# A change to a kernel

A Trainium2 kernel in raw Bass. Each change is traced through the code before it is run; then its result is given, and at the end why.

## The inputs

From the reference program:

~~~python
D_MODEL = 1024
BATCH = 1
SEQ = 512
DEPTH = 1
CHUNK = 64
N_LEFT_CHUNKS = 8
BAND = (N_LEFT_CHUNKS + 1) * CHUNK
ATT_HEADS = 8
ATT_HEAD_DIM = 64
D_ATT = ATT_HEADS * ATT_HEAD_DIM
D_CONV = D_MODEL // 2
CONV_WIDTH = 3
MAX_REL = 128
N_REL = 2 * MAX_REL + 1
EPS = 1e-6
NEG_BIG = -1e30
IN_SIZES = (D_ATT, D_ATT, D_ATT, D_ATT, D_CONV, D_CONV, D_CONV, D_CONV, D_MODEL, D_MODEL)
IN_COLS = sum(IN_SIZES)
IN_SPLITS = tuple(int(s) for s in np.cumsum(IN_SIZES)[:-1])
DEPTH_2 = 2
HEAD_DIM = 128
N_HEADS_A = 4
A_WIDTH = N_HEADS_A * HEAD_DIM
IDX_HEADS = 8
IDX_DIM = 64
IDX_TOPK_MAX = 256
N_HEADS_B = 4
GLA_DK = 64
GLA_DV = 128
GLA_GATE_RANK = 16
GLA_TAU = 16.0
B_WIDTH = N_HEADS_B * GLA_DV
N_HEADS_C = 8
C_WIDTH = N_HEADS_C * HEAD_DIM
SB_QBLOCK = 128
ROPE_THETA = 500000.0
ROPE_FRACTION = 4
D_FF = 4 * D_MODEL
N_EVEN = (DEPTH_2 + 1) // 2
N_ODD = DEPTH_2 // 2
AB_PROJ = sum(AB_SIZES)
_drawn_inputs = setup_inputs
def setup_inputs(seed=0):
    out = dict(first_inputs(seed))
    for name, value in second_inputs(seed + 1).items():
        if name != "x":
            out[name + "_2"] = value
    return out
def setup_inputs(seed=0):
    import zlib
    import numpy as np
    out = dict(_drawn_inputs(seed))
    spreads = {}
    factors = {'rel_bias': 4.642,
     'conv_b': 4.54,
     'gq_a_2': 8.0,
     'gk_a_2': 8.0,
     'b_gate_2': 2.978,
     'g_gla_2': 6.639,
     'gq_c_2': 8.0,
     'gk_c_2': 8.0}
    for name, (base, spread) in spreads.items():
        noise = np.random.default_rng([zlib.crc32(name.encode()), seed]).standard_normal(out[name].shape)
        drawn = base * np.exp(spread * noise) if base else spread * noise
        out[name] = __import__('jax').numpy.asarray(drawn.astype(out[name].dtype))
    for name, factor in factors.items():
        out[name] = (out[name] * factor).astype(out[name].dtype)
    return out
~~~

## The kernel

This version passes the check below. Parts that the changes do not touch are left out, as marked.

~~~python
from contextlib import ExitStack
import numpy as np
import concourse.bass as bass
from concourse import mybir
P = 128
S = 512
D = 1024
KC = D // P
NT = S // P
TW = 256
CH = 64
NCH = S // CH
# ... lines 13 to 17 left out
F = mybir.dt.float32
R = mybir.dt.float32r
# ... lines 20 to 44 left out
class Step:
# ... lines 46 to 50 left out
    def _at(self, base, per):
        return base if self.i is None else self.i * per + base
# ... lines 53 to 56 left out
    def tile_use(self, k):
        assert self.i is None or self.nt % 2 == 0
# ... lines 59 to 63 left out
class Tally:
    def __init__(self, eng, sem):
        self.eng, self.sem, self.done, self.k, self.i, self.per = eng, sem, 0, 0, None, 0
# ... lines 67 to 71 left out
    def step(self, ins):
        ins.then_inc(self.sem, 1)
        if self.i is None:
            self.done += 1
            self.eng.wait_ge(self.sem, self.done)
        else:
            self.k += 1
            self.eng.wait_ge(self.sem, self.i * self.per + (self.done + self.k))
def build(nc, xT, wst, par_d, wg_d, rb_d, small_d, swap_d, tab_d, out):
    with ExitStack() as ctx:
        def sb(name, shape, dt=F):
            return ctx.enter_context(nc.sbuf_tensor(name, shape, dt))
        def sem(name):
            return ctx.enter_context(nc.semaphore(name))
        raw = [sb(f"raw{s}", [P, KC, TW]) for s in range(2)]
        wh = [sb(f"wh{s}", [P, KC, TW], R) for s in range(2)]
        wl = [sb(f"wl{s}", [P, KC, TW], R) for s in range(2)]
        h = sb("h", [P, KC, S])
        nh = sb("nh", [P, KC, S], R)
        nl = sb("nl", [P, KC, S], R)
        ch = sb("ch", [P, KC, S], R)
        cl = sb("cl", [P, KC, S], R)
        mh, ml, oh, ol = ch, cl, nh, nl
        wide = sb("wide", [P, 16, S])
        tmp = sb("tmp", [P, 8, S])
        Sb = sb("Sb", [P, 1280])
        PT = sb("PT", [P, 1280])
        tabs = sb("tabs", [P, 4, S])
        sq = sb("sq", [P, 2, S])
        fb = sb("fb", [P, 2, S])
        extra = sb("extra", [P, 516])
        small = sb("small", [P, NSMALL])
        par = sb("par", [P, NPAR])
        wg = Sb[:, 1024:1280]
# ... lines 106 to 111 stand in the diff
        iw = sb("iw", [P, NT, 8])
        top8 = sb("top8", [P, 3, 8])
        ps = {b: ctx.enter_context(nc.psum_tensor(f"ps_{b}", [P, S], F))
              for b in ("G0", "G1", "C0", "C1", "C2", "AV", "ST", "SX")}
        ident = small[:, C_ID:C_ID + P]
        bias = tabs[:].rearrange("p a n -> p (a n)").rearrange("p (h n) -> p h n", h=8)
        nmax, ssum, rsum, eps_c, one_r = cols[:, 0:4], cols[:, 4:8], cols[:, 8:12], cols[:, 12:13], cols[:, 13:14]
        gq_scaled = cols[:, 14:15]
        rt = cols[:, 24:28]
# ... lines 121 to 126 stand in the diff
        raw_full = [sem(f"raw_full{s}") for s in range(2)]
        w_hi, w_lo = sem("w_hi"), sem("w_lo")
        done = {b: sem(f"done_{b}") for b in ps}
        moved = {b: sem(f"moved_{b}") for b in ps}
        consts_set, dve_set = sem("consts_set"), sem("dve_set")
        pool_step = sem("pool_step")
        dve_step, act_step = sem("dve_step"), sem("act_step")
        tanh_set, v_set = sem("tanh_set"), sem("v_set")
# ... lines 135 to 140 stand in the diff
        st_x, st_y, st_applied = sem("st_x"), sem("st_y"), sem("st_applied")
        n_f, n_hi, n_lo = sem("n_f"), sem("n_hi"), sem("n_lo")
        tables_in = sem("tables_in")
        rope_x, rope_c, rope_out, x_set = sem("rope_x"), sem("rope_c"), sem("rope_out"), sem("x_set")
        idx_acc = sem("idx_acc")
        g_log, g_scan, g_exp, g_prod, g_silu = (sem(n) for n in ("g_log", "g_scan", "g_exp", "g_prod", "g_silu"))
        sp_log, a_ready = sem("sp_log"), sem("a_ready")
        ob_lo = sem("ob_lo")
        stored = sem("stored")
        def passed(eng, sem_, n):
            eng.wait_ge(sem_, n + 1)
        use, count = {}, {}
        def book(bank, key):
            use[key] = (bank, count.get(bank, 0))
            count[bank] = count.get(bank, 0) + 1
        def book_scores(hd):
            for b in range(3):
                book(f"C{b}", ("score", hd, b))
        def book_turns(hd):
            for b in range(3):
                book(f"C{b}", ("turn", hd, b))
        MIX = (("C0", "C1", "C2"), ("ST", "SX", "AV"))
        MIX_Sb, MIX_PT = (Sb, SbB), (PT, PTB)
        MIX_MAX, MIX_SUM, MIX_REC = (nmax, cols[:, 32:36]), (ssum, cols[:, 36:40]), (rsum, cols[:, 40:44])
        def mix_use(i, bank, n):
            return i * (3 if bank == "AV" else 2) + (n + (bank == "SX"))
        IDX = [(t, hh) for t in (1, 2, 3) for hh in range(8)]
        book("SX", ("rt", 0))
        for i in range(4):
            for b in MIX[0] + MIX[1]:
                for n in range(3 if b == "AV" else 2):
                    assert b == "ST" or count.get(b, 0) == mix_use(i, b, n)
                    book(b, ("mix", i, b, n))
        book("AV", ("sum2",))
# ... lines 175 to 197 left out
        def book_group(prev, rope):
            for hd in (prev, prev + 1) if prev is not None else ():
# ... lines 200 to 204 left out
        for prev, rope in ((None, 5), (8, 9), (10, 0)):
            book_group(prev, rope)
        book("AV", ("rt", 4))
        for prev in (12, 14, 16, 18):
# ... lines 209 to 223 left out
        STAT, SQ = {}, {}
        nst = nsq = 0
        for key in ([("norm", 0), ("norm", 2), ("norm", 1)] + [("gla", p, j) for p in range(2) for j in range(2)]
                    + [("qk", n) for n in range(8)] + [("norm", 3), ("norm", 4)]
                    + [("qk", n) for n in range(8, 24)] + [("norm", 5)]):
            STAT[key], SQ[key] = nst, nsq
# ... lines 230 to 281 left out
        def _(pe):
            mm = nc.tensor.matmul
# ... lines 284 to 296 left out
            def three(o, ah, al, bh, bl, first, last):
                mm(o, ah, bh, start=first, stop=False)
                mm(o, ah, bl, start=False, stop=False)
                return mm(o, al, bh, start=False, stop=last)
            def project(st, k, tile, col, xh, xl, chunks=range(KC), xoff=0, each=None, end=False):
# ... lines 302 to 304 left out
                for c in chunks:
                    if each is not None:
# ... lines 307 to 311 left out
                o = take_block(st, k) if first else ps[f"G{st.bank(k)}"]
                s, col = st.slot(k // 2), k % 2 * P
                for c in chunks:
                    ins = three(o[:], wh[s][:, c, col:col + P], wl[s][:, c, col:col + P], xh[:, c, :], xl[:, c, :],
                                first and c == chunks[0], last and c == chunks[-1])
                if last:
                    give_block(ins, st, k)
            def project_v(st, k, tile, half, xh=mh, xl=ml, each=None):
                o = take_block(st, k)
                s = st.slot(tile)
                for a in range(2):
                    t = 2 * half + a
                    for c in range(KC):
                        if each is not None:
                            each(KC * a + c)
                        last = three(o[:, a * TW:(a + 1) * TW], xh[:, c, t * P:(t + 1) * P],
                                     xl[:, c, t * P:(t + 1) * P], wh[s][:, c, :],
                                     wl[s][:, c, :], c == 0, c == KC - 1)
                give_block(last, st, k)
            def norm_stat(n):
                pe.wait_ge(sq_added, ADD_OF[n] + (2 * KC if n == 2 else KC))
                if n == 2:
                    take(("sum2",))
                    mm(ps["AV"][:], ones[:], acc[1], start=True, stop=True).then_inc(done["AV"], 1)
                    pe.sem_inc(sq_used, 1)
                if n:
                    pe.wait_ge(st_applied, STAT[("norm", n)])
                mm(ps["ST"][:], ones[:], acc[0], start=True, stop=True).then_inc(sq_used, 1)
            def token_scales(n, r, at):
                take(("rt", n))
                pe.wait_ge(r_set, at)
                for t in range(NT):
                    last = mm(bank_of(("rt", n))[:, t:t + 1], r[:, t * P:(t + 1) * P], ones[:, 0:1] if n == 0 else ident[:, 0:1], start=True, stop=True)
                last.then_inc(done[use[("rt", n)][0]], 1)
# ... lines 346 to 351 stand in the diff
                before = hd >= 12
                for b in range(3):
                    take(("score", hd, b))
                for t in range(NT):
                    w = (t + 1) * P
                    last = mm(ps[f"C{CBANK[t]}"][:, COFF[t]:COFF[t] + w], q[rows, t * P:(t + 1) * P],
                              k[rows, 0:w], start=True, stop=not before)
                    if before:
                        last = mm(ps[f"C{CBANK[t]}"][:, COFF[t] + t * P:COFF[t] + w], ident_r[:], mask_r[:],
                                  start=False, stop=True)
                    if t:
                        last.then_inc(done[f"C{CBANK[t]}"], 1)
            def turns(hd, need):
                for b in range(3):
                    take(("turn", hd, b))
                for j in range(NT):
                    for t in range(j, NT):
                        if j == 0:
                            need(t)
                        last = nc.tensor.transpose(
                            ps[f"C{TBANK[j]}"][:, TBOFF[j] + (t - j) * P:TBOFF[j] + (t - j + 1) * P],
                            Sb[:, OFF[t] + j * P:OFF[t] + (j + 1) * P], ident)
                    if j != 2:
                        last.then_inc(done[f"C{TBANK[j]}"], 1)
            def weigh(v, rows, turned):
                for j in range(NT):
                    passed(pe, moved[f"C{TBANK[j]}"], turned(TBANK[j]))
                    last = mm(ps["AV"][rows, j * P:S], v(j), PT[:, TOFF[j]:TOFF[j] + (NT - j) * P],
                              start=j == 0, stop=j == NT - 1)
                return last
            for b in ps:
                pe.sem_inc(done[b], 1)
            pe.wait_ge(consts_set, 1)
# ... lines 385 to 409 left out
            with pe.Fori(0, 4) as i:
# ... lines 411 to 416 left out
                def sc():
# ... lines 418 to 422 left out
                    for t in range(NT):
                        w = (t + 1) * P
                        for a in range(2):
                            rows, b = slice(64 * a, 64 * a + 64), MIX[a][CBANK[t]]
                            ins = mm(ps[b][:, COFF[t]:COFF[t] + w], qs[rows, t * P:(t + 1) * P], ks[rows, 0:w],
# ... lines 428 to 442 left out
                def av():
                    passed(pe, moved["AV"], mix_use(i, "AV", 2))
                    pe.wait_ge(v_set, i * 2 + 2)
                    for j in range(NT):
                        for a in range(2):
                            b = MIX[a][TBANK[j]]
                            passed(pe, moved[b], mix_use(i, b, 2))
                            ins = mm(ps["AV"][64 * a:64 * a + 64, j * P:S], tmp[:, 2, j * P + 64 * a:j * P + 64 * a + 64],
# ... lines 451 to 489 left out
            def perm(r, x):
# ... lines 491 to 495 left out
                mm(ps["SX"][:], small[:, C_P:C_P + P], x, start=True, stop=True).then_inc(done["SX"], 1)
# ... lines 497 to 505 left out
            def index_score(n):
# ... lines 507 to 510 left out
                mm(bank_of(("idx", n))[:, 0:w], wide[rows, hh // 2, t * P:(t + 1) * P], wide[rows, 4, 0:w],
# ... lines 512 to 515 left out
            kdt = Sb[:, 0:S]
            for p in range(2):
                st = Step("gla", p)
                def gate_products(p):
# ... lines 520 to 528 left out
                    mm(ps["SX"][:], wg[32:48, p * P:(p + 1) * P], wide[32:48, 15, :],
# ... lines 530 to 532 left out
                for k in range(6):
# ... lines 534 to 554 left out
                    if k == 4:
# ... lines 556 to 558 left out
                        for c in range(NCH - 1):
# ... lines 560 to 563 left out
                            last = mm(bank_of(key)[:, col:col + 256],
# ... lines 565 to 568 left out
                        for a in range(2):
# ... lines 570 to 572 left out
                            for t in range(NT):
                                last = mm(bank_of(key)[:, t * P:(t + 1) * P], km[rows, t * P:(t + 1) * P],
# ... lines 575 to 579 left out
                for a in range(2):
# ... lines 581 to 586 left out
                    for t in range(NT):
                        last = mm(o[:, t * P:(t + 1) * P], vg[:, t, a * P:(a + 1) * P],
                                  PT[:, a * S + t * P:a * S + (t + 1) * P], start=t == 0, stop=False,
                                  skip_group_check=True)
                    for c in range(1, NCH):
                        last = mm(o[:, c * CH:(c + 1) * CH],
# ... lines 593 to 597 left out
            def attention_group(name, g, hd, prev, rope, qk0, need, set_sem, set_at, each0=None, ahead=None):
# ... lines 599 to 626 left out
                if prev is not None:
# ... lines 628 to 632 left out
                if hd is None:
# ... lines 634 to 638 left out
                    project_some(so_, 0, oh, ol, standing, True, False)
                    do_turns(0)
                    project_some(so_, 1, oh, ol, standing[:2], True, False)
                    do_av(0, prev)
                    do_scores(1)
                    project_some(so_, 1, oh, ol, standing[2:], False, False)
                    c = OUT_CHUNK(prev)
                    mixed(c)
                    project_some(so_, 0, oh, ol, [c], False, False)
                    project_some(so_, 1, oh, ol, [c], False, False)
# ... lines 649 to 651 left out
                    for k in range(2):
                        project_some(so_, k, oh, ol, [c + 1], False, True)
# ... lines 654 to 661 left out
                head_stat(("qk", qk0))
                if prev is not None:
# ... lines 664 to 666 left out
                head_stat(("qk", qk0 + 1))
                if prev is not None:
# ... lines 669 to 672 left out
                head_stat(("qk", qk0 + 2))
                block_(4, 2, 0)
                if prev is not None:
# ... lines 676 to 678 left out
                head_stat(("qk", qk0 + 3))
                if prev is not None:
# ... lines 681 to 694 left out
            def rest_of_output(name):
                for k in range(2, 8):
# ... lines 697 to 699 left out
                    project(st, k % 4, k % 4 // 2, k % 2 * P, oh, ol)
# ... lines 701 to 706 left out
            def mlp(name, n, hid0):
                def part(i, first=False):
# ... lines 709 to 715 left out
                    for k in range(8, 16):
                        if k % 2 == 0:
                            need_tile(st, k // 2)
                        project(st, k, k // 2, k % 2 * P, oh, ol, each=hidden if k == 8 else None)
                part(0, first=True)
                with pe.Fori(1, 3) as i:
                    part(i)
                part(3)
            mlp("ffn0", 3, 0)
            pe.wait_ge(masks_set, 1)
            for g in range(4):
                attention_group("stick", g, 12 + 2 * g, 10 + 2 * g if g else None, 0, 8 + 4 * g,
                                broken, x_set, 4 * g, fed_by(4) if g == 0 else None)
            attention_group("stick", 4, None, 18, 0, 0, broken, x_set, 16,
                            ahead=(Step("outc", 0), [0, 1, 2, 3, 4, 5], mixed1))
            rest_of_output("outc")
            mlp("ffn1", 5, 32)
        @block.scalar
        def _(act):
            A = nc.scalar.activation
            chain = Tally(act, act_step)
            def split(st, k, kb=None):
                kb = 2 * k if kb is None else kb
                s = st.slot(k + 1)
                act.wait_ge(raw_full[s], st.tile_use(k + 1) * 16 + 16)
                passed(act, done["G1"], st.block_use(kb))
                A(wh[s][:], raw[s][:], ACT.Copy).then_inc(w_hi, 1)
            def ready_block(st, k):
                passed(act, done[f"G{st.bank(k)}"], st.block_use(k) + 1)
                return ps[f"G{st.bank(k)}"]
            def copy_out(dst, st, k, scale=1.0, src=lambda o: o[:]):
                o = ready_block(st, k)
                A(dst, src(o), ACT.Copy, scale=scale).then_inc(moved[f"G{st.bank(k)}"], 1)
            def square(key, src):
# ... lines 750 to 755 stand in the diff
                chain.step(A(tmp[:, 5, :], tmp[:, 7, :], ACT.Ln))
                chain.step(A(tmp[:, 5, :], tmp[:, 5, :], ACT.Exp, scale=-0.5))
                A(tmp[:, 6, :], tmp[:, 5, :], ACT.Square).then_inc(st_y, 1)
            def chunk(x, c):
                return x[:, c, :] if isinstance(c, int) else x[:, bass.ds(c, 1), :].rearrange("p a n -> p (a n)")
            def col_at(x, c):
                return x[:, c:c + 1] if isinstance(c, int) else x[:, bass.ds(c, 1)]
            def feed(n, c, odd):
                if not isinstance(c, int):
                    act.sem_inc(carried, 1)
                A(chunk(mh, c), chunk(h, c), ACT.Copy, scale=col_at(GAIN[n], c)).then_inc(n_hi, 1)
                for a in range(2 if n == 2 else 1):
                    j, b = (c * 2 + a, a) if n == 2 else (c, odd)
                    act.wait_ge(sq_added, j + (ADD_OF[n] - 1))
                    if not isinstance(c, int):
                        act.sem_inc(carried, 1)
                    A(sq[:, (SQ[("norm", n)] + b) % 2, :], chunk(h, c), ACT.Square,
                      scale=col_at(GAIN[1], c) if a else 1.0).then_inc(sq_ready, 1)
            def exp_scores(hh, at):
                for t in range(NT):
                    act.wait_ge(s_max, at(t))
                    w = (t + 1) * P
                    A(Sb[:, OFF[t]:OFF[t] + w], Sb[:, OFF[t]:OFF[t] + w], ACT.Exp, bias=nmax[:, t:t + 1],
                      accum_out=ssum[:, t:t + 1]).then_inc(s_exp, 1)
            def turned_out(at):
                for b, (lo, w) in enumerate(((0, 512), (512, 384), (896, 384))):
                    passed(act, done[f"C{b}"], at(b))
                    A(PT[:, lo:lo + w], ps[f"C{b}"][:, 0:w], ACT.Copy).then_inc(moved[f"C{b}"], 1)
            def functions(table):
                nc.scalar.preload_act_table_set(table)
            LOG, TANH = "natural_log_exp_and_others", "exp_and_others"
            functions(LOG)
            act.wait_ge(raw_full[0], 16)
            A(wh[0][:], raw[0][:], ACT.Copy).then_inc(w_hi, 1)
            act.wait_ge(par_in, 16)
            for c in range(KC):
                act.wait_ge(h_in[c], 16)
                A(mh[:, c, :], h[:, c, :], ACT.Copy, scale=GAIN[0][:, c:c + 1]).then_inc(n_hi, 1)
                if c >= 2:
                    act.wait_ge(sq_added, c - 1)
                A(sq[:, c % 2, :], h[:, c, :], ACT.Square).then_inc(sq_ready, 1)
# ... lines 797 to 800 left out
            def tanh_half(dst, st, k):
                return A(dst, ready_block(st, k)[:], ACT.Tanh, scale=0.5)
            for k in range(8):
# ... lines 804 to 807 left out
                if k < 4:
                    o = ready_block(st, k)
                    j, half = 8 + k // 2 * 4, k % 2
                    for a in range(2):
                        t = 2 * half + a
                        last = A(wide[:, j:j + 4:2, t * P:(t + 1) * P],
# ... lines 814 to 818 left out
                if 1 <= k < 4:
                    for c in ((0, 1, 2, 3), (4, 5), (6, 7))[k - 1]:
                        act.wait_ge(n_f, c + 1)
                        A(nh[:, c, :], tmp[:, c % 2, :], ACT.Copy).then_inc(n_hi, 1)
# ... lines 823 to 829 left out
            with act.Fori(0, 4) as i:
# ... lines 831 to 834 left out
                def exponentials(a):
                    for t in range(NT):
                        act.wait_ge(s_max, i * 8 + (4 * a + t + 1))
                        x = MIX_Sb[a][:, OFF[t]:OFF[t] + (t + 1) * P]
                        A(x, x, ACT.Exp, bias=MIX_MAX[a][:, t:t + 1], accum_out=MIX_SUM[a][:, t:t + 1]).then_inc(s_exp, 1)
                def turned(a):
                    for b, (lo, w) in zip(MIX[a], ((0, 512), (512, 384), (896, 384))):
                        passed(act, done[b], mix_use(i, b, 2))
                        A(MIX_PT[a][:, lo:lo + w], ps[b][:, 0:w], ACT.Copy).then_inc(moved[b], 1)
# ... lines 844 to 861 left out
            def out_projection(name, n):
                act.wait_ge(sq_used, STAT[("norm", n)])
# ... lines 864 to 879 left out
            def values_out(dst, st, k, half):
                o = ready_block(st, k)
                for a in range(2):
                    t = 2 * half + a
                    last = A(dst[:, a * TW:(a + 1) * TW], o[:, a * TW:(a + 1) * TW], ACT.Copy, scale=rt[:, t:t + 1])
                last.then_inc(moved[f"G{st.bank(k)}"], 1)
            def index_relu(n):
# ... lines 887 to 891 left out
                A(sq[:, n % 2, 0:w], bank_of(("idx", n))[:, 0:w], ACT.Relu, scale=0.125).then_inc(
# ... lines 893 to 895 left out
            for p in range(2):
# ... lines 897 to 902 left out
                A(tmp[:, 2, :], ps["SX"][:], ACT.Identity, bias=par[:, BGATE + p:BGATE + p + 1]).then_inc(moved["SX"], 1)
                settled(act, ("gate", p))
                chain.step(A(tmp[:, 3, :], tmp[:, 2, :], ACT.Abs))
                chain.step(A(tmp[:, 3, :], tmp[:, 3, :], ACT.Exp, scale=-1.0))
                A(tmp[:, 3, :], tmp[:, 3, :], ACT.Ln, bias=1.0).then_inc(g_log, 1)
                for k in range(6):
                    if k == 4:
                        split(st, 2)
                    if k == 1:
                        act.wait_ge(g_scan, 3 * p + 1)
                        A(eb, tmp[:, 3, :], ACT.Exp, scale=1 / 16).then_inc(g_exp, 1)
                        act.wait_ge(g_scan, 3 * p + 2)
                        A(qm, tmp[:, 2, :], ACT.Exp, scale=1 / 16).then_inc(g_exp, 1)
                        A(km, tmp[:, 2, :], ACT.Exp, scale=-1 / 16).then_inc(g_exp, 1)
                        act.wait_ge(g_scan, 3 * p + 3)
                        A(kd, kd, ACT.Exp, scale=1 / 16).then_inc(g_exp, 1)
# ... lines 919 to 923 left out
                    elif k == 4:
                        ready(act, ("turnk", p))
                        A(Sb[:, 0:S], ps["C0"][:], ACT.Copy).then_inc(moved["C0"], 1)
# ... lines 927 to 930 left out
                        A(tmp[:, 5, :], Sb[:, 512:1024], ACT.Tanh, scale=0.5).then_inc(g_silu, 1)
                    elif k == 5:
                        stands(act, st, k)
                        A(tmp[:, 6, :], tmp[:, 4, :], ACT.Tanh, scale=0.5).then_inc(g_silu, 1)
# ... lines 935 to 946 left out
            def attention_group(name, g, hd, prev, qk0, soft):
                st = Step(name, g)
                def evac_qk(n, k):
                    if qk0 + n >= 2:
                        act.wait_ge(st_applied, STAT[("qk", qk0 + n - 2)] + 1)
                    copy_out(tmp[:, n % 2, :], st, k)
                    stands(act, st, k)
                    square(("qk", qk0 + n), tmp[:, n % 2, :])
                def weights(hh):
                    if soft:
                        exp_scores(hh, lambda t: 4 * hh + t + 1)
                        return
                    for banks in HALVES:
                        for b, lo, w in banks:
                            ready(act, ("score", hh, b))
                            last = A(Sb[:, lo:lo + w], ps[f"C{b}"][:, 0:w], ACT.Abs)
                        x = Sb[:, banks[0][1]:lo + w]
                        chain.step(last)
                        chain.step(A(x, x, ACT.Exp, scale=-1.0))
                        A(x, x, ACT.Ln, bias=1.0).then_inc(sp_log, 1)
                def exponential(hh):
                    if not soft:
                        for banks in HALVES:
                            b, lo, w = banks[-1]
                            settled(act, ("score", hh, b))
                            x = Sb[:, banks[0][1]:lo + w]
                            A(x, x, ACT.Exp).then_inc(a_ready, 1)
                def turn(hh):
                    turned_out(lambda b: use[("turn", hh, b)][1] + 1)
                if hd is None:
# ... lines 977 to 984 left out
                if soft and g == 0:
                    rsqrt(("gla", 1, 1))
                if prev is not None:
                    weights(prev)
                evac_qk(0, 0)
                if prev is not None:
                    exponential(prev)
                evac_qk(1, 1)
                rsqrt(("qk", qk0))
                if prev is not None:
# ... lines 995 to 999 left out
                rsqrt(("qk", qk0 + 1))
                if prev is not None:
# ... lines 1002 to 1004 left out
                if prev is not None:
                    exponential(prev + 1)
                values_out(wide[:, (3 if g % 2 else 12), :], st, 4, 0)
                rsqrt(("qk", qk0 + 2))
                if prev is not None:
                    turn(prev + 1)
                values_out(wide[:, (4 if g % 2 else 13), :], st, 5, 1)
                rsqrt(("qk", qk0 + 3))
# ... lines 1013 to 1016 left out
            def mlp(name, hid0, key, n):
                def part(i, first=False, last=False):
                    st = Step(name, i)
                    for k in range(8):
# ... lines 1021 to 1025 left out
                        A(oh[:, k, :], tmp[:, k % 2, :], ACT.Square).then_inc(hid_hi, 1)
# ... lines 1027 to 1035 left out
                if n:
                    act.wait_ge(sq_used, STAT[("norm", n)])
                part(3, last=n is not None)
# ... lines 1039 to 1045 left out
        def _(pool):
            g = nc.gpsimd
            g.memset(ones[:], 1.0).then_inc(consts_set, 1)
            def add_squares(n, c, odd):
                for a in range(2 if n == 2 else 1):
                    j, b = (c * 2 + a, a) if n == 2 else (c, odd)
                    pool.wait_ge(sq_ready, j + (SQ[("norm", n)] + 1))
                    pool.wait_ge(sq_added, j + (ADD_OF[n] - (1 if n == 2 else 0)))
                    g.tensor_tensor(acc[a], acc[a], sq[:, (SQ[("norm", n)] + b) % 2, :], ALU.add).then_inc(sq_added, 1)
            def clear(n):
                if n:
                    pool.wait_ge(sq_used, STAT[("norm", n)])
# ... lines 1058 to 1061 left out
            for c in range(KC):
                if c:
                    pool.wait_ge(sq_added, c)
                pool.wait_ge(sq_ready, c + 1)
                g.tensor_tensor(acc[0], acc[0], sq[:, c % 2, :], ALU.add).then_inc(sq_added, 1)
# ... lines 1067 to 1106 left out
            def split(st, k):
# ... lines 1108 to 1110 left out
                for c in range(KC):
                    ins = g.tensor_tensor(wl[s][:, c, :], raw[s][:, c, :], wh[s][:, c, :].bitcast(F), ALU.subtract)
# ... lines 1113 to 1143 left out
            def mlp(name, hid0, n):
# ... lines 1145 to 1156 left out
                part(3, last=n is not None)
# ... lines 1158 to 1161 left out
        def _(dve):
# ... lines 1163 to 1165 left out
            def split(st, k, kb=None):
                s = st.slot(k + 1)
                dve.wait_ge(w_hi, st.tile(k + 1) + 1)
                v.tensor_tensor(wl[s][:], raw[s][:], wh[s][:].bitcast(F), ALU.subtract).then_inc(w_lo, 1)
# ... lines 1170 to 1178 left out
            def parts(hi, lo, x, sem_):
                step(v.tensor_copy(hi, x))
                v.tensor_tensor(lo, x, hi.bitcast(F), ALU.subtract).then_inc(sem_, 1)
            stt, ts, tt = v.scalar_tensor_tensor, v.tensor_scalar, v.tensor_tensor
# ... lines 1183 to 1186 left out
            def mean_square(key, n, eps=None):
                dve.wait_ge(sq_used, STAT[key] + 1)
                if eps is None:
                    return ts(tmp[:, 7, :], ps["ST"][:], 1.0 / n, EPS, ALU.mult, ALU.add)
                return stt(out=tmp[:, 7, :], in0=ps["ST"][:], scalar=1.0 / n, in1=eps, op0=ALU.mult, op1=ALU.add)
# ... lines 1192 to 1202 left out
            def low(n, c):
                dve.wait_ge(n_hi, c + (8 * LO_OF[n] + 1))
                stt(out=chunk(ml, c), in0=chunk(h, c), scalar=col_at(GAIN[n], c), in1=chunk(mh, c).bitcast(F),
                    op0=ALU.mult, op1=ALU.subtract).then_inc(n_lo, 1)
# ... lines 1207 to 1217 left out
            tt(gain2[:], par[:, G_FINAL:G_FINAL + KC], par[:, G_MIX0:G_MIX0 + KC], ALU.mult).then_inc(dve_set, 1)
            dve.wait_ge(dve_set, 1)
            dve.wait_ge(w_hi, 1)
            tt(wl[0][:], raw[0][:], wh[0][:].bitcast(F), ALU.subtract).then_inc(w_lo, 1)
# ... lines 1222 to 1235 left out
            for c in range(KC):
                dve.wait_ge(n_hi, KC + c + 1)
                tt(nl[:, c, :], tmp[:, c % 2, :], nh[:, c, :].bitcast(F), ALU.subtract).then_inc(n_lo, 1)
# ... lines 1239 to 1257 left out
            with dve.Fori(0, 4) as i:
# ... lines 1259 to 1266 left out
                def biased(a):
# ... lines 1268 to 1270 left out
                    def near(lo, hi):
                        return bias[:, bass.ds(i * 2 + a, 1), lo:hi].rearrange("p a n -> p (a n)")
# ... lines 1273 to 1299 left out
                moved_block(tt(up[:, 2:2 + S], o, tmp[:, 4, :], ALU.mult), st, 3)
                step(ts(conv, up[:, 2:2 + S], col(CW2), col(CB), ALU.mult, ALU.add))
                step(stt(out=conv, in0=up[:, 1:1 + S], scalar=col(CW1), in1=conv, op0=ALU.mult, op1=ALU.add))
                step(stt(out=conv, in0=up[:, 0:S], scalar=col(CW0), in1=conv, op0=ALU.mult, op1=ALU.add))
                split(st, 2)
                reciprocals(0)
                moved_block(tt(conv, ready_block(st, 4), conv, ALU.mult), st, 4)
# ... lines 1307 to 1313 left out
                tt(dyn(cl, 4), fb[:, 1, :], dyn(ch, 4).bitcast(F), ALU.subtract).then_inc(cat_lo, 1)
# ... lines 1315 to 1319 left out
                step(tt(dyn(cl, 0), fb[:, 0, :], dyn(ch, 0).bitcast(F), ALU.subtract))
                dve.sem_inc(moved["AV"], 1)
            chain.end(4)
            with dve.Fori(0, 2) as i:
                st = Step("join1", i)
                chain.loop(i, 8)
                for t in range(2):
                    split(st, t)
                    for c in range(2):
# ... lines 1329 to 1337 left out
                        step(tt(fb[:, 0, :], fb[:, 0, :], fb[:, 1, :], ALU.add))
                        step(ts(at(nh, 0), fb[:, 0, :], 0.5, None, ALU.mult))
                        stt(out=at(nl, 0), in0=fb[:, 0, :], scalar=0.5, in1=at(nh, 0).bitcast(F), op0=ALU.mult,
                            op1=ALU.subtract).then_inc(y_lo, 1)
                        dve.wait_ge(y_lo, i * 4 + (n + 1))
            chain.end(2)
            def residual(name, n):
                if name == "outab":
                    dve.wait_ge(w_lo, TILE0["outab"] + 1)
                with dve.Fori(0, 2) as i:
                    st = Step(name, i)
                    for t in range(2):
                        split(st, t)
                        for c in range(2):
                            k = 2 * t + c
                            hk = chunk(h, i * 4 + k)
                            moved_block(tt(hk, hk, ready_block(st, k), ALU.add), st, k)
# ... lines 1355 to 1358 left out
            step(v.memset(extra[:, 0:S], 1.0))
            step(v.memset(extra[:, 0:S:CH], 0.0))
            idx = wide[:, 5:8, :].rearrange("p a n -> p (a n)")[:, 0:1280]
            def rope_add(r, sin, cos_part, dst):
                ready(dve, ("perm", r))
                moved_use(tt(tmp[:, 4, :], ps["SX"][:], sin, ALU.mult), ("perm", r))
                dve.wait_ge(rope_c, r + 1)
                ins = tt(dst, tmp[:, 4, :], cos_part, ALU.add)
# ... lines 1367 to 1371 left out
            for k in range(6):
                if k % 2 == 0:
                    split(st, k // 2)
                if k == 0:
                    ready(dve, ("sum2",))
                    dve.wait_ge(sq_used, STAT[("norm", 1)] + 1)
                    step(ts(tmp[:, 4, :], ps["ST"][:], EPS / D, EPS * EPS, ALU.mult, ALU.add))
# ... lines 1379 to 1386 left out
                moved_block(tt(dst, ready_block(st, k), r2, ALU.mult), st, k)
# ... lines 1388 to 1403 left out
            def index_add(n):
# ... lines 1405 to 1409 left out
                if hh == 0:
                    ins = ts(acc, sq[:, n % 2, 0:w], wcol, None, ALU.mult)
                else:
                    ins = stt(out=acc, in0=sq[:, n % 2, 0:w], scalar=wcol, in1=acc, op0=ALU.mult, op1=ALU.add)
# ... lines 1414 to 1434 left out
            def head_out(p, a, meanwhile=lambda: None):
# ... lines 1436 to 1441 left out
                parts(oh[:, 4 + 2 * p + a, :], ol[:, 4 + 2 * p + a, :], fb[:, 0, :], ob_lo)
                dve.wait_ge(ob_lo, 2 * p + a + 1)
            for p in range(2):
# ... lines 1445 to 1447 left out
                step(stt(out=tmp[:, 2, :], in0=tmp[:, 2, :], scalar=0.0, in1=tmp[:, 3, :], op0=ALU.min, op1=ALU.subtract))
                v.tensor_tensor_scan(tmp[:, 3, :], extra[:, 0:S], tmp[:, 2, :], 0.0, ALU.mult, ALU.add).then_inc(g_scan, 1)
                dve.wait_ge(g_scan, 3 * p + 1)
                tt(tmp[:, 2, :].rearrange("p (c t) -> p c t", t=CH), cum,
                   cum[:, :, 31:32].to_broadcast([P, NCH, CH]), ALU.subtract).then_inc(g_scan, 1)
                if p:
                    settled(dve, ("turnk", 0))
                tt(wide[:, 12, :].rearrange("p (c t) -> p c t", t=CH), cum[:, :, 63:64].to_broadcast([P, NCH, CH]),
                   cum, ALU.subtract).then_inc(g_scan, 1)
                for k in range(6):
# ... lines 1458 to 1462 left out
                    if p and k == 0:
                        step(tt(wide[:, 0, :], r2, r2, ALU.mult))
# ... lines 1465 to 1468 left out
                    if k >= 4:
                        moved_block(tt(so[k - 4], ready_block(st, k), r2, ALU.mult), st, k)
# ... lines 1471 to 1474 left out
                        for n in range(16, 20):
                            index_add(n)
                    if k == 4:
                        for c in range(NCH - 1):
                            key, col = state_bank(p, c)
                            ready(dve, key)
                            inc = bank_of(key)[:, col:col + 256]
                            new = states[:, c * 256:(c + 1) * 256]
                            if c == 0:
                                ins = v.tensor_copy(new, inc)
                            else:
                                ins = stt(out=new, in0=states[:, (c - 1) * 256:c * 256],
                                          scalar=eb[:, c * CH + CH - 1:c * CH + CH], in1=inc, op0=ALU.mult, op1=ALU.add)
                            if c in (2, 3, 5, 6):
                                moved_use(ins, key)
                            else:
                                step(ins)
                        for a in range(2):
                            key = ("gatt", p, a)
                            ready(dve, key)
                            moved_use(tt(PT[:, a * S:(a + 1) * S].rearrange("p (t n) -> p t n", t=NT),
                                         bank_of(key)[:].rearrange("p (t n) -> p t n", t=NT),
                                         small[:, C_GM:C_GM + P].rearrange("p (a n) -> p a n", a=1).to_broadcast([P, NT, P]),
                                         ALU.mult), key)
                    if p == 0 and k != 4:
                        for n in range(4 * k, 4 * k + 4):
                            index_add(n)
                    if p == 0 and k in (1, 3, 5):
                        close_index(k // 2 + 1)
                    select(*(((0, 0, 0), (0, 0, 0), (6, 0, 0), (6, 0, 0), (0, 0, 0), (2, 2, 0)),
                             ((0, 1, 1), (0, 1, 1), (0, 2, 2), (0, 1, 1), (0, 0, 0), (0, 2, 2)))[p][k])
                head_out(p, 0, lambda: select(*((2, 2, 0), (0, 1, 1))[p]))
            step(ts(gq_scaled, par[:, GQC:GQC + 1], P ** -0.5, None, ALU.mult))
# ... lines 1508 to 1513 stand in the diff
                    if soft:
                        gain = par[:, GKA:GKA + 1] if n % 2 else par[:, GQA:GQA + 1]
                        dst, sem_ = tmp[:, 2 + (rope + n) % 2, :], rope_x
                    else:
                        gain = par[:, GKC:GKC + 1] if n % 2 else gq_scaled
                        dst, sem_ = wide[:, 8 + n, :], x_set
                    stands(dve, st, n)
                    stt(out=dst, in0=tmp[:, n % 2, :], scalar=gain, in1=y, op0=ALU.mult, op1=ALU.mult).then_inc(sem_, 1)
                    applied()
                def rotated_last(g_):
                    r = 4 + 4 * g_
                    rope_add(r, tabA[1], wide[:, 14 + r % 2, :], wide[:, 11, :])
                def rotated(n):
                    if soft:
                        r = rope + n
                        rope_add(r, tabA[1], wide[:, 14 + r % 2, :], wide[:, 8 + n, :])
                def weights(hh):
                    if soft:
                        for t in range(NT):
                            key = ("score", hh, CBANK[t])
                            w = (t + 1) * P
                            ready(dve, key)
                            ins = stt(out=Sb[:, OFF[t]:OFF[t] + w], in0=bank_of(key)[:, COFF[t]:COFF[t] + w],
                                      scalar=P ** -0.5, in1=idx[:, OFF[t]:OFF[t] + w], op0=ALU.mult, op1=ALU.add)
                            if t:
                                moved_use(ins, key)
                        maxima(4 * hh + 4)
                        return
                    for n, banks in enumerate(HALVES):
                        dve.wait_ge(sp_log, 2 * (hh - 12) + n + 1)
                        for b, lo, w in banks:
                            last = stt(out=Sb[:, lo:lo + w], in0=ps[f"C{b}"][:, 0:w], scalar=0.0,
                                       in1=Sb[:, lo:lo + w], op0=ALU.max, op1=ALU.add)
# ... lines 1547 to 1549 left out
                            last = v.tensor_tensor_scan(suffix[:, back][:, ::-1], extra[:, 0:(t + 1) * P],
                                                        Sb[:, back][:, ::-1], 0.0, ALU.mult, ALU.add)
                        step(last)
                        for b, lo, w in banks:
                            moved_use(tt(Sb[:, lo:lo + w], ps[f"C{b}"][:, 0:w], suffix[:, lo:lo + w], ALU.subtract),
                                      ("score", hh, b))
                def output(hh):
                    key = ("av", hh)
                    c = hh - (8 if soft else 12)
                    ready(dve, key)
                    step(v.tensor_copy(oh[:, c, :], bank_of(key)[:]))
                    tt(ol[:, c, :], bank_of(key)[:], oh[:, c, :].bitcast(F), ALU.subtract).then_inc(moved["AV"], 1)
                if hd is None:
                    for x in range(2):
                        weights(prev + x)
                        if soft and x == 0:
                            rotated_last(g)
                        output(prev + x)
                    return
                choose = select if soft and g == 0 else lambda *rounds: None
                if soft:
                    if g == 0:
                        head_out(1, 1)
                else:
                    split(st, 0)
                if not soft and g == 0:
                    mean_square(("norm", 4), D).then_inc(st_x, 1)
                    newton(("norm", 4), tmp[:, 5, :]).then_inc(r_set, 1)
                    dve.wait_ge(r_set, 3)
                    step(ts(far_eps, tmp[:, 7, :], EPS, None, ALU.mult))
                    applied()
                    ready(dve, ("rt", 4))
                    moved_use(v.tensor_copy(rt, ps["AV"][:, 0:4]), ("rt", 4))
                if prev is not None:
# ... lines 1584 to 1589 stand in the diff
                apply(1)
                rotated(0)
# ... lines 1592 to 1598 stand in the diff
                    choose(0, 0, 1)
                    rotated(2)
                    apply(3)
                    choose(0, 0, 2)
                else:
                    split(st, 2)
                    apply(2)
                    apply(3)
                if soft and g == 0:
                    assert taken[1:] == [TOPK // 8] * 3
                    step(ts(idx[:, P:1280], idx[:, P:1280], -3.2e38, NEG, ALU.is_gt, ALU.mult))
                if prev is not None:
# ... lines 1611 to 1616 stand in the diff
            attention_group("dsa", 2, None, 10, 0, 0, True)
            residual("outab", 3)
            def mlp(name, hid0, key, n):
                def part(i, first=False, last=False):
                    st = Step(name, i)
                    for k in range(8):
                        if k % 2 == 0:
                            split(st, k // 2)
                        if first and k == 0:
                            rsqrt(key, D)
                        moved_block(stt(out=tmp[:, k % 2, :], in0=ready_block(st, k), scalar=0.0, in1=tmp[:, 5, :],
                                        op0=ALU.max, op1=ALU.mult), st, k)
                        dve.wait_ge(hid_sq, i * 8 + (hid0 + k + 1))
                        dve.wait_ge(hid_hi, i * 8 + (hid0 + k + 1))
                        tt(ol[:, k, :], tmp[:, 2 + k % 2, :], oh[:, k, :].bitcast(F), ALU.subtract).then_inc(hid_lo, 1)
                        dve.wait_ge(hid_lo, i * 8 + (hid0 + k + 1))
                    for k in range(8, 16):
                        if k % 2 == 0:
                            split(st, k // 2)
                        moved_block(tt(h[:, k - 8, :], h[:, k - 8, :], ready_block(st, k), ALU.add), st, k)
                        if last:
                            low(n, k - 8)
                part(0, first=True)
                applied()
                with dve.Fori(1, 3) as i:
                    part(i)
                part(3, last=n is not None)
            mlp("ffn0", 0, ("norm", 3), 4)
            step(v.memset(extra[:, 0:S], 1.0))
            for g in range(4):
                attention_group("stick", g, 12 + 2 * g, 10 + 2 * g if g else None, 0, 8 + 4 * g, False)
            attention_group("stick", 4, None, 18, 0, 0, False)
            residual("outc", 5)
            mlp("ffn1", 32, ("norm", 5), None)
# ... lines 1651 to 1700 left out
def rotary(head):
# ... lines 1702 to 1704 left out
    ang = (np.arange(S, dtype=np.float32)[:, None] * inv.astype(np.float32)[None, :]).T
    cos, sin, swap = np.ones((P, S), np.float32), np.zeros((P, S), np.float32), np.zeros((P, P), np.float32)
# ... lines 1707 to 1723 left out
def kernel(**inputs):
# ... lines 1725 to 1737 left out
    out = nc.dram_tensor("outT", (D, S), F, kind="ExternalOutput").ap()
# ... lines 1739 to 1741 left out
~~~

## The check

Each version is built for the chip and then run in the instruction-level simulator with its race detector on. The run must end, and the outputs must be finite and agree with the reference within bounds. A version can fail by a data race, a semaphore race, a deadlock, NaN or inf, wrong values, a read of memory that it has not written, or a refusal by the build. The simulator fills memory that was never written with NaN and refuses most reads of bytes that still belong to an earlier tile. The race detector takes semaphore waits and drains, with what follows from them, as order. Queue order serves between TensorE's matmuls and transposes, except in the row-tile case below; on another engine it does not order a compute instruction's write after an earlier compute instruction's read, whatever the distance. It also counts as data races, when nothing orders them, two engines on one PSUM bank and 32-partition quadrant, reads included; two matmuls from different row tiles of one tiling mode into one bank and quadrant; and two Pool instructions in which different Q7 cores both read or both write the same 16 partitions, the cores being counted from each operand's start partition. A wait on an engine's compute instruction covers its earlier compute instructions. Most reads of SBUF or PSUM bytes last written under another tensor's name are refused, padding included.

## Change 1, to the kernel above

~~~diff
--- before.py
+++ after.py
@@ -106,6 +106,7 @@
         ones = sb("ones", [P, P])
         ident_r = sb("ident_r", [P, P], R)
         mask_r = sb("mask_r", [P, P], R)
+        ones_r = sb("ones_r", [P, P], R)
         SbB = sb("SbB", [P, 1280])
         PTB = sb("PTB", [P, 1280])
         cols = sb("cols", [P, 48])
@@ -121,6 +122,7 @@
         gain2 = sb("gain2", [P, KC])
         acc = [fb[:, n, :] for n in range(2)]
         far_eps = wide[:, 7, :]
+        sq_parts = [(oh[:, 6 + n, :], ol[:, 6 + n, :]) for n in range(2)]
         bfar = cols[:, 16:24]
         loaded, par_in = sem("loaded"), sem("par_in")
         h_in = [sem(f"h_in{k}") for k in range(KC)]
@@ -135,6 +137,7 @@
         s_max, s_exp, s_rec, p_ready = sem("s_max"), sem("s_exp"), sem("s_rec"), sem("p_ready")
         cat_lo, y_lo, hid_sq, hid_hi, hid_lo = (sem(n) for n in ("cat_lo", "y_lo", "hid_sq", "hid_hi", "hid_lo"))
         h_final = sem("h_final")
+        sq_low = sem("sq_low")
         sq_ready, sq_added, sq_used, acc_set = (sem(n) for n in ("sq_ready", "sq_added", "sq_used", "acc_set"))
         masks_set = sem("masks_set")
         r_set, carried = sem("r_set"), sem("carried")
@@ -346,6 +349,12 @@
             def head_stat(key):
                 q = SQ[key]
                 pe.wait_ge(st_applied, STAT[key])
+                if key[0] == "qk" and key[1] >= 8:
+                    n = key[1] - 8
+                    pe.wait_ge(sq_low, n + 1)
+                    mm(ps["ST"][:], ones_r[:], sq_parts[n % 2][0], start=True, stop=False)
+                    mm(ps["ST"][:], ones_r[:], sq_parts[n % 2][1], start=False, stop=True).then_inc(sq_used, 1)
+                    return
                 pe.wait_ge(sq_ready, q + 1)
                 mm(ps["ST"][:], ones[:], sq[:, q % 2, :], start=True, stop=True).then_inc(sq_used, 1)
             def scores(hd, q, k, rows):
@@ -750,6 +759,8 @@
                 q, m = SQ[key], STAT[key]
                 after_norm = [k for k in STAT if STAT[k] == m - 1][0][0] == "norm"
                 act.wait_ge(sq_used, m if after_norm else m - 1)
+                if key[0] == "qk" and key[1] >= 8:
+                    A(sq_parts[(key[1] - 8) % 2][0], src, ACT.Square)
                 A(sq[:, q % 2, :], src, ACT.Square).then_inc(sq_ready, 1)
             def rsqrt(key):
                 act.wait_ge(st_x, STAT[key] + 1)
@@ -1508,6 +1519,12 @@
             suffix = wide[:, 0:3, :].rearrange("p a n -> p (a n)")[:, 0:1280]
             def attention_group(name, g, hd, prev, rope, qk0, soft):
                 st = Step(name, g)
+                def square_low(*blocks_):
+                    for n in blocks_ if not soft else ():
+                        hi, lo = sq_parts[n % 2]
+                        q = SQ[("qk", qk0 + n)]
+                        dve.wait_ge(sq_ready, q + 1)
+                        tt(lo, sq[:, q % 2, :], hi.bitcast(F), ALU.subtract).then_inc(sq_low, 1)
                 def apply(n):
                     y = rsqrt(("qk", qk0 + n), P, wide[:, 0, :] if soft else far_eps,
                               lambda: choose(0, 1, 1))
@@ -1584,6 +1601,7 @@
                     weights(prev)
                 if soft and g:
                     rotated_last(g)
+                square_low(0, 1)
                 apply(0)
                 if not soft:
                     split(st, 1)
@@ -1592,7 +1610,10 @@
                 choose(0, 0, 1)
                 if prev is not None:
                     output(prev)
+                square_low(2)
+                if prev is not None:
                     weights(prev + 1)
+                square_low(3)
                 rotated(1)
                 if soft:
                     apply(2)
@@ -1611,6 +1632,7 @@
                     output(prev + 1)
             dve.wait_ge(tables_in, 64)
             step(v.tensor_copy(ident_r[:], ident))
+            step(v.tensor_copy(ones_r[:], ones[:]))
             v.tensor_copy(mask_r[:], small[:, C_SN:C_SN + P]).then_inc(masks_set, 1)
             for g in range(2):
                 attention_group("dsa", g, 8 + 2 * g, 6 + 2 * g if g else None, 5 + 4 * g, 4 * g, True)
~~~

### Trace

1. Hunks in order.
 - `ones_r`: a new float32r tile of 512 bytes per partition.
 - `sq_parts`: names chunks 6 and 7 of `oh`/`ol` (that is, `nh`/`nl`).
 - `sq_low`: a new semaphore.
 - `head_stat`: for qk index 8 and above it waits on `sq_low` and issues two float32r matmuls into `ST` instead of one fp32 matmul on `sq`.
 - ACT `square`: adds a Square into the hi part.
 - `square_low`: DVE writes lo as square minus hi. It is called for blocks 0, 1 before `apply(0)`, for 2 after `output(prev)`, for 3 after `weights(prev + 1)`.
 - `step(v.tensor_copy(ones_r[:], ones[:]))` comes before `masks_set`.

2. Do the groups agree on which path is taken? The dsa groups have qk0 = 0 and 4, hence qk 0..7. The stick groups pass `8 + 4 * g`, hence 8..23. `square_low` is empty when soft, and the PE and ACT test `key[1] >= 8`. Group 4 has hd None and returns early. The `gla` keys fail on `key[0]`. The three engines agree.

3. Counts of `sq_low`. Stick g=0 makes 1, 2, 3, 4; g=1 makes 5..8; g=3 makes 13..16. The PE waits `n + 1` with n = key - 8: 1 for qk 8, 7 for qk 14, 16 for qk 23. Only DVE increments, in block order, so each value has one meaning.

4. Is `ones_r` written before it is read? DVE copies it from `ones`, which Pool sets with `consts_set`. The PE passes `pe.wait_ge(consts_set, 1)` before any matmul, and DVE has since waited on `sq_used` increments of those matmuls, so the memset is ordered before the copy. `step` waits for the copy, the mask copy then raises `masks_set`, and `pe.wait_ge(masks_set, 1)` stands before the stick groups. `step` counts in Python, so one extra step shifts no constant.

5. First use of chunks 6 and 7 after ffn0. The old accesses are ffn0's hidden parts: ACT writes `oh`, DVE writes `ol`, PE reads both. ACT's first new Square follows `ready_block` of a stick block, whose `done` is raised by a PE matmul later than ffn0's. PE completion is in order, so the reads are over. DVE's first lo write follows `sq_ready`, which ACT raised after that same wait.

6. Reuse with parity. For qk 10, ACT writes `sq_parts[0][0]` after `act.wait_ge(sq_used, m - 1)`, meaning the stats through qk 8 are finished. The qk 8 matmul pair came after `sq_low` 1, so DVE's reads of hi and of `sq` are finished too. For qk 8 itself the stricter `m` applies, being after norm 4. DVE's write of lo for qk 10 follows `sq_ready` of qk 10 and thus the same fact. At qk 23 nothing differs.

7. Does the PE see hi complete? The hi Square precedes the `sq` Square carrying `sq_ready`; a wait on an engine's compute instruction covers its earlier compute instructions. DVE waits on `q + 1`, then raises `sq_low`, and the PE follows from it. This closes in both directions.

8. Do the attention outputs overwrite these chunks? `output(hh)` writes chunk hh - 12. Group 1 gives 0, 1; group 2 gives 2, 3; group 3 gives 4, 5. Chunks 6 and 7 belong to heads 18 and 19, written in group 4, after DVE's `mean_square` waited on `sq_used` of qk 23. The printed early output projection names chunks 0..5 first and takes 6 and 7 after `mixed(c)`.

9. Values and legality. The Trainium skill's PSUM page says a first matmul with the flag overwrites and the next one adds where the bit is set, so hi then lo in `ST` sum correctly. Both operands are float32r, as with `ident_r` and `mask_r`. The lo term restores what hi lost in rounding. The bank-wide clear in `ST` meets no open group, because each earlier group there ended with `stop=True`; `pe.wait_ge(st_applied, STAT[key])` still stands first, so DVE has read the previous statistic.

10. Does DVE's new wait close a cycle at blocks 0 and 1? `square_low(0, 1)` needs ACT's `evac_qk(1, 1)`, which stands before `rsqrt(("qk", qk0))` in ACT. `apply(0)` already needed that rsqrt, so DVE was waiting on it before. The PE's stat for qk0 needs only the first increment. DVE reaches it after `weights(prev)`, whose scores had to precede ACT's `evac_qk(0, 0)` anyway. In group 0, `ready(dve, ("rt", 4))` stands before it, and the PE's call of `token_scales` for 4 is in lines left out; it must precede the first head stat.

11. Blocks 2 and 3. The PE's stat 2 now also waits on DVE past `output(prev)`, which needs the av of prev. Stat 2 is followed by `block_(4, 2, 0)`; the lines between stats 1 and 2 are left out, so the place of that av is not shown. The sequence in the hd None branch runs `do_turns(0)`, `do_av(0, prev)`, `do_scores(1)`, and there is a prev branch between stats 1 and 2. `square_low(3)` follows `weights(prev + 1)`, so an ACT order with weights or exponential before block 3's evacuation does not stall it, provided the scores of prev + 1 stand before stat 3, which `apply(2)` already forced through `st_applied`.

12. Are blocks 2 and 3 fed by a split that now comes later? `split(st, 0)` makes tile 1 (blocks 2, 3) and runs before. `split(st, 1)` makes tile 2 and stands before `apply(1)`. `split(st, 2)`, which now follows `square_low(3)`, makes tile 3, the next group's. No cycle arises there.

13. Space. The printed big tiles come to 220,688 bytes without `small`, `par` and minor tiles; NSMALL and NPAR are left out, so the total cannot be formed. Growth is 512 bytes.

14. Weighing. No printed line gives a race, an unwritten read or a wrong value. The riskiest new access is ACT's hi write into `oh` chunks 6 and 7, closed by `act.wait_ge(sq_used, m if after_norm else m - 1)`. The remaining doubt is a deadlock through the PE lines left out, then space. The forecast is that it passes.

Verdict before the run: it passes the check (chance of passing: 77 in 100).

### Result

The version passed the check. It also gave the right result on a Trainium2 chip.

## Why change 1 passed

A near version was refused by the build:

~~~text
AssertionError: ran out of SBUF while allocating tensor PTB (dt.float32[128, 1280]); need 5120B, have 2080B (base=227264, top=229344)
  line 1762, in kernel: build(nc, *args, out)
  line 112, in build: PTB = sb("PTB", [P, 1280])
  line 83, in sb: return ctx.enter_context(nc.sbuf_tensor(name, shape, dt))
~~~

From that version to this one:

~~~diff
--- before.py
+++ after.py
@@ -108,5 +108,4 @@
         mask_r = sb("mask_r", [P, P], R)
         ones_r = sb("ones_r", [P, P], R)
-        sqp = sb("sqp", [P, 2, 2, S], R)
         SbB = sb("SbB", [P, 1280])
         PTB = sb("PTB", [P, 1280])
@@ -124,5 +123,5 @@
         acc = [fb[:, n, :] for n in range(2)]
         far_eps = wide[:, 7, :]
-        sq_parts = [(sqp[:, n, 0, :], sqp[:, n, 1, :]) for n in range(2)]
+        sq_parts = [(oh[:, 6 + n, :], ol[:, 6 + n, :]) for n in range(2)]
         bfar = cols[:, 16:24]
         loaded, par_in = sem("loaded"), sem("par_in")
~~~

The easiest break is where the split squares live. `sq_parts` names chunks 6 and 7 of `oh` and `ol`, which ffn0 uses before and heads 18 and 19 use after. The code decides: `act.wait_ge(sq_used, m if after_norm else m - 1)` holds ACT's hi write until the stat two earlier has finished (for qk 8, the one just before). `pe.wait_ge(sq_low, n + 1)` gives the PE both parts. `output(hh)` reaches `c = hh - (8 if soft else 12)` equal to 6 and 7 only in group 4, after the stat of qk 23.

The near version held the parts in a tile of their own, `sqp`: 2 x 2 x 512 x 4 = 8192 bytes per partition. The message says `PTB` needs 5120 bytes and has 2080. Without `sqp` the same point has 10272 bytes, and `PTB` leaves 5152. The printed `cols`, `iw`, `top8` and `gain2` take 192 + 128 + 96 + 32 = 448 more. So the alias is what lets the build fit. The waits above are not its price: the lines that differ touch no wait, and the near version has the same ones. A version with the alias and without those waits was not run.

The trace in hindsight. Steps 5 to 8 decided it: they follow the reused chunks from ffn0 through the parity of two to heads 18 and 19. Steps 10 and 11 rested on left-out PE and ACT lines (the place of `token_scales`, of the av of `prev`, of ACT's evacuations); the pass settles that no deadlock arises. Step 13's 220,688 recounts as the sum without `ones_r`; with it, 221,200. Step 13 left the space open; the message closes it, since `base=227264` less 8192 plus 5120 is 224192, plus 448 is 224640, under `top=229344`.

To carry over. When a change puts new scratch into chunks of an existing tile to save SBUF, trace the last reader before, the reuse distance within, and the first writer after; and add up the bytes a separate tile would need.
